# A change to a kernel

A Trainium2 kernel in raw Bass. Each change is traced through the code before it is run; then its result is given, and at the end why.

## The inputs

From the reference program:

~~~python
D_MODEL = 1024
BATCH = 1
SEQ = 256
DEPTH = 2
D_MIX = D_MODEL
D_RG = D_MIX // 2
RG_BLOCKS = 8
RG_BLOCK_W = D_RG // RG_BLOCKS
CONV_W = 4
RG_C = 8.0
GLA_HEADS = 4
GLA_VD = D_MIX - D_RG
GLA_KD = GLA_VD // 2
GLA_DK = GLA_KD // GLA_HEADS
GLA_DV = GLA_VD // GLA_HEADS
GLA_RANK = 16
GLA_TAU = 16.0
GLA_CHUNK = 64
D_IN = 2 * D_RG + 2 * GLA_KD + 2 * GLA_VD + GLA_RANK
D_FF = 2816
N_EXPERTS = 8
TOP_K = 2
N_DENSE = (DEPTH + 1) // 2
N_MOE = DEPTH // 2
EPS = 1e-6
DEPTH_2 = 1
GRID_W = 64
CTX_LEN = 256
HEAD_DIM = 64
A_HEADS = 4
R_HEADS = 4
R_DK = 64
R_DV = 128
A_QK = A_HEADS * 2 * HEAD_DIM
A_V = A_HEADS * 2 * HEAD_DIM
R_QK = R_HEADS * R_DK
R_V = R_HEADS * R_DV
D_IN_2 = 2 * A_QK + A_V + 2 * R_QK + 2 * R_V
D_MIX_2 = A_V + R_V
Q_BLOCK = 128
RET_CHUNK = 128
ROPE_BASE = 10000.0
N_EXPERTS_2 = 64
N_GROUPS = 8
TOPK_GROUPS = 4
TOP_K_2 = 8
D_EXPERT = D_MODEL // 4
D_SHARED = D_MODEL // 4
ROUTED_SCALE = 2.5
MOE_BLOCK = 128
NORM_EPS = 1e-6
_drawn_inputs = setup_inputs
def setup_inputs(seed=0):
    out = dict(first_inputs(seed))
    for name, value in second_inputs(seed + 1).items():
        if name != "x":
            out[name + "_2"] = value
    return out
def setup_inputs(seed=0):
    import zlib
    import numpy as np
    out = dict(_drawn_inputs(seed))
    spreads = {}
    factors = {'rg_ba': 31.975,
     'rg_bx': 6.36,
     'lambda_q2_2': 3.128,
     'lambda_k2_2': 8.0,
     'dattn_norm_g_2': 3.303,
     'ret_norm_g_2': 3.69}
    for name, (base, spread) in spreads.items():
        noise = np.random.default_rng([zlib.crc32(name.encode()), seed]).standard_normal(out[name].shape)
        drawn = base * np.exp(spread * noise) if base else spread * noise
        out[name] = __import__('jax').numpy.asarray(drawn.astype(out[name].dtype))
    for name, factor in factors.items():
        out[name] = (out[name] * factor).astype(out[name].dtype)
    return out
~~~

## The kernel

This version passes the check below. Parts that the changes do not touch are left out, as marked.

~~~python
from contextlib import ExitStack
import concourse.bass as bass
from concourse import mybir
F32 = mybir.dt.float32
U32 = mybir.dt.uint32
ALU = mybir.AluOpType
ACT = mybir.ActivationFunctionType
AX = mybir.AxisListType.X
P = 128
T = 256
TT = T // P
D = 1024
KD = D // P
CW = 256
RING = 9
# ... lines 16 to 18 left out
LAYERS = 2
RG = 512
CH = 64
NCH = T // CH
FF = 2816
# ... lines 24 to 30 stand in the diff
    0, 128, 256, 512, 768, 1024, 1152, 1408, 1664, 1668)
C_SU = C_IOTA + T
C_N = C_SU + P
V_ADAB, V_G1, V_G2 = 0, 48, 56
V_CONVW, V_CONVB, V_BA, V_BX, V_LAM, V_BG, V_GLAG, V_EXTRA = 64, 80, 84, 88, 92, 96, 98, 99
V_ROWS = 107
W_DG, W_RG, W_FG, W_C, W_CC = 64, 65, 66, 74, 82
# ... lines 38 to 72 left out
def build(nc, A, cst, rel, out):
    with ExitStack() as ctx:
        def sb(name, shape, dt=F32):
            return ctx.enter_context(nc.sbuf_tensor(name, shape, dt))
        sems = {}
        def sem(name):
            if name not in sems:
                sems[name] = ctx.enter_context(nc.semaphore(name))
            return sems[name]
        SLOT = KD * CW
        arena = sb("arena", [P, RING * SLOT + 11264 + 3 * 2048])
        TMP = arena[:, RING * SLOT:RING * SLOT + 11264]
        o3 = RING * SLOT + 11264
        mixf, Dretf, sqf = (arena[:, o3 + 2048 * n:o3 + 2048 * (n + 1)] for n in range(3))
        mixT = mixf.rearrange("p (k t) -> p k t", k=KD)
        Dret = Dretf.rearrange("p (h t) -> p h t", h=HEADS)
        sq = sqf.rearrange("p (k t) -> p k t", k=KD)
# ... lines 90 to 93 left out
        C = sb("C", [P, C_N])
        VT = sb("VT", [P, 3, P])
        VN = sb("VN", [P, 3, P])
        rstd = sb("rstd", [P, T])
        ffn_s = sb("ffn_s", [P, 2, T])
        ffn_a = sb("ffn_a", [P, 2, T])
# ... lines 100 to 110 left out
        meta = sb("meta", [P, 6, E2], mybir.dt.int32)
        ident = C[:, C_ID:C_ID + P]
        B = [ctx.enter_context(nc.psum_tensor(f"B{i}", [P, 512], F32)) for i in range(8)]
# ... lines 114 to 155 left out
        rope_t = ffn_a[:, :, :].rearrange("p b t -> p (b t)")
        heT = hflat[:, 2048:4096]
        Pe = ffn_g[:, 0:2, :]
        y1 = TMP[:, 0:KD * (A1 + T)].rearrange("p (k s) -> p k s", k=KD)
        w1s = TMP[:, 6144:6144 + 2 * (A1 + T)].rearrange("p (a s) -> p a s", a=TT)
        o2 = PAIR_SLOTS * SLOT
        first_round = dict(name="pair", P=ffn_g[:, 2, :], W=ffn_g[:, 3, :], heT=hflat[:, 2048:3072],
                           s=ffn_s[:, 0, :], a=ffn_a[:, 0, :], aw=ffn_g[:, 0:2, :].rearrange("p s t -> p (s t)"),
                           Y=hflat[:, 3072:4096])
        more_round = dict(name="more", P=arena[:, o2:o2 + 256], W=arena[:, o2 + 256:o2 + 512],
                          heT=arena[:, o2 + 512:o2 + 1536], s=ffn_s[:, 1, :], a=ffn_a[:, 1, :],
                          aw=arena[:, o2 + 1536:o2 + 2048], Y=arena[:, o2 + 2048:o2 + 3072])
        RT = TMP[:, 8192:]
        rank = rank_t[:, :, :]
        gts = small[:, 512:640].rearrange("p (a e) -> p a e", a=TT)
        msk = RT[:, 2304:2304 + 2 * E2].rearrange("p (a e) -> p a e", a=TT)
# ... lines 172 to 177 stand in the diff
        WIN2 = [1536, 1792, 2048, 2304, 512, 768, 1024, 1280, 0, 256, 2560, 2816]
        stream, uses, last_in = [], [0] * (RING + BESIDE), [None] * (RING + BESIDE)
        n_plain, next_slot, beside = [0], [0], range(RING, RING + BESIDE)
        def add(what, release, slot=None):
            if slot is None:
# ... lines 183 to 196 left out
        marks, base, tile0 = {}, {}, [0]
# ... lines 198 to 267 left out
        def ffn_weights(ph, s):
# ... lines 269 to 275 left out
            else:
                w1, w3, w2, c = A["exp_w1_2"][0][s], A["exp_w3_2"][0][s], A["exp_w2_2"][0][s], 0
# ... lines 278 to 281 left out
            return v1[:, :, bass.ts(c, CW)], v3[:, :, bass.ts(c, CW)], v2_[c]
        def slot_view(n):
            return arena[:, stream[n]["slot"] * SLOT:(stream[n]["slot"] + 1) * SLOT]
        def piece(n):
            return slot_view(n).rearrange("p (k f) -> p k f", k=KD)
        def piece_down(n):
            return slot_view(n).rearrange("p (k f) -> p k f", k=2)
        def arrived(eng, n, later=0):
            eng.wait_ge(piece_sem[stream[n]["slot"]], (later + stream[n]["use"]) * 16)
        def uses_per_expert(n):
            return 4 if stream[n]["slot"] < 6 else 3
# ... lines 293 to 298 stand in the diff
                p = stream[n]
                if p["free"] is not None:
                    name, value = p["free"]
                    sp.wait_ge(sem(name), value)
                if isinstance(p["what"], tuple):
                    ph, s, part = p["what"]
                    if ph == "f2":
                        s, part = 2 * s + part % 2, part // 2
                    dst = piece_down(n) if part == 2 else piece(n)
                    src = ffn_weights(ph, (s // STEPS1, s % STEPS1) if ph == "f1" else s)[part]
                else:
                    dst, src = piece(n), p["what"]
                sp.dma_start(dst, src).then_inc(piece_sem[p["slot"]], 16)
            def load_loop(ph, count, step):
                n0 = marks[ph][0]
                tiles = 2 * step(0, 0)[1]
                pieces = tiles // 2 * 3
                for n in range(n0, n0 + pieces):
                    load(n)
                with sp.Fori(1, count) as i:
                    for n in range(n0 + pieces, n0 + 2 * pieces):
                        name, value = stream[n]["free"]
                        sp.wait_ge(sem(name), i * tiles + (value - tiles))
                        part = (n - n0) % 3
# ... lines 323 to 328 stand in the diff
            for n in range(marks["win2"][0], marks["end"][0]):
                load(n)
            with sp.Fori(1, PAIRS // 2) as i:
                for n in range(marks["f2"][0], marks["end"][0]):
                    name, value = stream[n]["release"]
                    sp.wait_ge(sem(name), (i - 1) * 2 + value)
                    _, p, q = stream[n]["what"]
                    sp.dma_start(piece(n) if q < 4 else piece_down(n), ffn_weights("f2", i * 4 + (2 * p + q % 2))[q // 2])\
                      .then_inc(piece_sem[stream[n]["slot"]], 16)
            sp.wait_ge(sem("out_tile"), 2)
            sp.dma_start(out.rearrange("b (a p) d -> p (b a) d", p=P),
                         hflat[:, 0:2048].rearrange("p (a d) -> p a d", a=TT)).then_inc(sem("stored"), 16)
            sp.wait_ge(sem("stored"), 16)
        XN, CN = TMP[:, 0:2048], TMP[:, 2048:4096]
        @block.gpsimd
        def _(pool):
# ... lines 345 to 370 stand in the diff
            for k, name in enumerate(("lambda_q1_2", "lambda_k1_2", "lambda_q2_2", "lambda_k2_2")):
                pool.dma_start(small[:, 256 + 64 * k:320 + 64 * k],
                               A[name][0:1, :].to_broadcast([P, 64])).then_inc(sem("vec_in"), 16)
            def layer_weights(l):
                s = sem("small_w_in")
                pool.dma_start(wf[:], A["w_in"][l].rearrange("(k p) f -> p k f", p=P)[:, :, 2560:2576]).then_inc(s, 16)
                pool.dma_start(wg2[:], A["gla_wg2"][l]).then_inc(s, 16)
                for bd, name in ((wa_bd, "rg_wa"), (wx_bd, "rg_wx")):
                    for half in range(2):
                        src = A[name][l].rearrange("(c b) d e -> b d c e", b=2)[half]
                        pool.dma_start(bd[64 * half:64 * half + 64, :, 64 * half:64 * half + 64],
                                       src).then_inc(s, 16)
            pool.wait_ge(sem("pool_zero"), 2)
            layer_weights(0)
            pool.dma_start(router[:, :, 0:8], A["router_w"][0].rearrange("(k p) f -> p k f", p=P)).then_inc(sem("router_in"), 16)
# ... lines 386 to 388 left out
            pool.dma_start(router[:], A["router_w_2"][0].rearrange("(k p) f -> p k f", p=P)).then_inc(sem("router_in"), 16)
            pool.dma_start(small[:, 192:256], A["router_bias_2"][0:1, :].to_broadcast([P, 64])).then_inc(sem("router_in"), 16)
        def by_class(eng, c, body):
            for k, width in enumerate(CLASSES):
                with eng.If(c == k):
                    body(width)
        def load_meta(eng, row, e, most, least=0):
            return eng.value_load(meta[0:1, row, bass.ds(e, 1)], min_val=least, max_val=most)
        def further_rounds(eng, p, body):
            some = load_meta(eng, 0, p, 1)
            with eng.If(some == 1):
                for r in (3, 2):
                    flag = load_meta(eng, r, p, 1)
                    with eng.If(flag == 1):
                        body(load_meta(eng, 2 + r, p, 3 * PAIRS, 1), r)
                body(load_meta(eng, 1, p, 3 * PAIRS, 1), 1)
        def each_pair(eng, pair):
            pair(0, 0, 0, first=True)
            with eng.Fori(0, PAIRS // 2 - 1) as i:
# ... lines 408 to 414 stand in the diff
            def transpose_in(src, half):
                for k in range(KD):
                    last = nc.tensor.transpose(B[2 * half + k // 4][:, (k % 4) * P:(k % 4 + 1) * P],
                                               src[:, k * P:(k + 1) * P], ident)
                last.then_inc(sem("xin_ready"), 1)
            def ada_unit(n):
                name, u = units[n]
                pe.wait_ge(sem("ada_used"), unit_pieces_before(n + 1))
                for i in range(2):
                    for m in range(2):
                        o = 64 + 48 * i + 2 * u + m if name == "ada2" else 2 * (2 * u + i) + m
                        last = mm(B[7][:, o:o + 1], ffn_g[:, 2 * (n % 2) + i, m * P:(m + 1) * P], ones[:, 0:1],
# ... lines 427 to 434 stand in the diff
                arrived(pe, n)
                w = piece(n)
                for m in range(2):
                    dst = B[bank[m]][:, 0:width] if width > T else B[bank][:, m * T:(m + 1) * T]
                    for k in range(KD):
                        last = mm(dst, w[:, k, m * P:(m + 1) * P], rhs[:, k, 0:width],
                                  start=(k == 0), stop=(k == KD - 1))
                last.then_inc(sem("plain_used"), 1)
            def project_nat(n, bank, lhs):
                arrived(pe, n)
                w = piece(n)
                for a in range(len(lhs)):
                    for k in range(KD):
                        last = mm(B[bank[a // 2]][:, (a % 2) * CW:(a % 2 + 1) * CW], lhs[a](k), w[:, k, :],
                                  start=(k == 0), stop=(k == KD - 1))
                last.then_inc(sem("plain_used"), 1)
            def out_proj(name, banks, release):
                n0 = marks[name][0]
# ... lines 453 to 462 left out
            def mixer1(l):
# ... lines 464 to 468 left out
                n0 = marks[f"win{l}"][0]
# ... lines 470 to 515 left out
                for h in range(HEADS):
                    rows = slice(64 * (h % 2), 64 * (h % 2) + 64)
# ... lines 518 to 529 left out
                for b in range(2):
                    pe.wait_ge(sem("gla_sq_ready"), 2 * l + b + 1)
                    mm(B[b][:, :], ones[:], sqf[:, b * 512:(b + 1) * 512], start=True, stop=True).then_inc(sem("gla_ss_ready"), 1)
# ... lines 533 to 556 left out
            def up_tile(n, m, rhs, width, later=None, bank=4):
# ... lines 558 to 564 left out
                last.then_inc(sem("h_ready"), 1)
            def down_tile(n, m, a_value, width, first, last_tile, later=None):
                pe.wait_ge(sem("a_ready"), a_value)
# ... lines 568 to 570 left out
                for d in range(KD):
                    o = d * width
                    last = mm(B[o // 512][:, o % 512:o % 512 + width], w[:, m, d * P:(d + 1) * P],
                              ffn_a[:, m, 0:width], start=(first and o % 512 == 0), stop=last_tile,
                              skip_group_check=True)
                last.then_inc(sem("down_done"), 1)
            def dense(ph):
                starts, t0 = step_at[ph], base[ph]
# ... lines 579 to 581 left out
                for f in range(tiles):
# ... lines 583 to 587 left out
                    down_tile(starts[f // 2], f % 2, t0 + f + 1, T, f == 0, f + 1 == tiles)
# ... lines 589 to 591 left out
            def gather(g0, e, width):
                pe.wait_ge(sem("Pe_ready"), e + (g0 + 1))
                for half in range(2):
                    if width == 256 and half == 1:
                        pe.wait_ge(sem("heT_ready"), e * 2 + (2 * g0 + 1))
                    for kk in range(4):
                        k = 4 * half + kk
                        o = (half * 512 if width <= P else 0) + kk * width
                        for a in range(TT):
# ... lines 601 to 614 stand in the diff
                            later = lambda n: e * uses_per_expert(n) + i
                            av = e * (2 * STEPS1) + i * 6 + (t0 + 2 * s)
                            up_tile(n, 1, hh, width, later)
                            if first:
                                pe.wait_ge(sem("outs_read"), e + 2)
                            down_tile(n, 0, av + 1, width, first, False, later)
                            if not end:
                                up_tile(n + 3, 0, hh, width, later)
                            down_tile(n, 1, av + 2, width, False, end, later)
                        pe.wait_ge(sem("heT_ready"), e * 2 + 2)
                        up_tile(n0, 0, hh, width, lambda n: e * uses_per_expert(n))
                        for s in range(3):
                            step(s, first=(s == 0))
                        with pe.Fori(1, 3) as i:
                            for s in range(3):
                                step(s, i)
# ... lines 631 to 633 left out
            def pair_gather(b, v):
                pe.wait_ge(sem(b["name"] + "_P"), v)
                for half in range(2):
# ... lines 637 to 641 left out
                    last.then_inc(sem(b["name"] + f"_he{half}"), 1)
# ... lines 643 to 660 left out
            def pair_down(b, v, n, later):
# ... lines 662 to 664 left out
                for half in range(2):
# ... lines 666 to 670 left out
                    last.then_inc(sem(b["name"] + f"_y{half}"), 1)
# ... lines 672 to 706 left out
            def combine_slots(b0, blocks, y, ws):
                def turn(b):
                    if b:
                        pe.wait_ge(sem("block_in"), 2 * (b0 + b))
                    else:
                        pe.wait_ge(sem("outs_read"), E1 + 2)
                        pe.wait_ge(sem("w_kept"), E1)
# ... lines 714 to 727 left out
            def mixer2():
                n0 = marks["win2"][0]
# ... lines 730 to 757 left out
                for g in range(6):
                    if g >= 2:
                        pe.wait_ge(sem("rope_done"), g - 1)
                    for m in range(2):
                        src = [rq[:, m, :], rk[:, m, :], k2[:, m, T:], k2[:, 2 + m, T:], q2[:, m, :], q2[:, 2 + m, :]][g]
# ... lines 763 to 786 left out
                for b in range(2):
                    pe.wait_ge(sem("ret_sq"), b + 1)
                    mm(B[b][:, :], ones[:], sqf[:, b * 512:(b + 1) * 512], start=True, stop=True).then_inc(sem("ret_ss"), 1)
# ... lines 790 to 807 left out
            def ret_out(h):
# ... lines 809 to 817 left out
                for dr in range(2):
                    last = mm(dst, S2[r, h // 2, dr, :], qdec[r, dr, h // 2, :], start=False, stop=(dr == 1),
                              skip_group_check=True)
                last.then_inc(sem("ret_o"), 1)
            def att_T(g):
# ... lines 823 to 825 left out
                for c in range(4):
                    last = nc.tensor.transpose(B[4][:, c * P:(c + 1) * P], pex[:, g % 2, 0, c * P:(c + 1) * P], ident)
                last.then_inc(sem("aT_psum"), 1)
            def att_out(h):
                pe.wait_ge(sem("aT_ready"), 2 * h + 2)
                for c in range(4):
                    vt = [2, 3, 0, 1][c]
                    last = mm(B[5 + h // 2][:, (h % 2) * T:(h % 2 + 1) * T], v2[:, vt, h * P:(h + 1) * P],
                              paT[:, h % 2, c, :], start=(c == 0), stop=(c == 3))
                last.then_inc(sem("att_o"), 1)
                if h % 2:
                    pe.wait_ge(sem("att_sq"), h // 2 + 1)
                    mm(B[7][:, :], ones[:], sqf[:, (h // 2) * 512:(h // 2 + 1) * 512], start=True, stop=True).then_inc(sem("att_ss"), 1)
# ... lines 839 to 844 stand in the diff
            pe.wait_ge(sem("x_in"), 16)
            for a in range(TT):
                transpose_in(XN[:, a * D:(a + 1) * D], a)
            pe.wait_ge(sem("c_act"), 1)
# ... lines 849 to 853 left out
            for l in range(LAYERS):
# ... lines 855 to 878 left out
            pe.wait_ge(sem("outs_read"), E1 + 4)
# ... lines 880 to 884 left out
            for a in range(TT):
                for k in range(KD):
                    last = nc.tensor.transpose(B[2 * a + k // 4][:, (k % 4) * P:(k % 4 + 1) * P],
                                               xT[:, k, a * P:(a + 1) * P], ident)
                last.then_inc(sem("outT_ready"), 1)
        plain_at = {}
        for name in ("win0", "wout0", "win1", "wout1", "win2", "wout2"):
            plain_at[name] = marks[name][1]
        @block.scalar
        def _(act):
            fn = nc.scalar.activation
            count = [0]
            def link(ins):
                count[0] += 1
                ins.then_inc(sem("act_chain"), 1)
                act.wait_ge(sem("act_chain"), count[0])
            eps = small[:, 20:21]
            one = small[:, 21:22]
# ... lines 903 to 909 stand in the diff
                act.wait_ge(sem("h_ready"), value)
                fn(ffn_s[:, m, 0:width], B[4 + m][:, 0:width], ACT.Silu).then_inc(sem("s_ready"), 1)
            def dense(ph):
                for f in range(2 * len(step_at[ph])):
                    silu(f % 2, base[ph] + f + 1, T)
            def rows_of_h(l):
                for a in range(TT):
                    act.wait_ge(sem("hn_psum"), 2 * l + a + 1)
                    for half in range(2):
                        ins = fn(hn[:, a, half * 512:(half + 1) * 512], B[2 * a + half][:, :], ACT.Copy)
                    ins.then_inc(sem("outs_read"), 1)
            def keep_gathered(g0, e, width):
                for half in range(2):
                    act.wait_ge(sem("he_psum"), e * 2 + (2 * g0 + half + 1))
                    if width <= P:
                        ins = fn(heT[:, half * 4 * width:(half + 1) * 4 * width], B[6 + half][:, 0:4 * width], ACT.Copy)
                    else:
                        for b in range(2):
                            ins = fn(heT[:, half * 1024 + b * 512:half * 1024 + (b + 1) * 512], B[6 + b][:, :], ACT.Copy)
                    ins.then_inc(sem("heT_ready"), 1)
            def keep_outputs(y, value, start, width):
                act.wait_ge(sem("down_done"), value)
                per = 512 // width
                for b in range(KD // per):
                    ins = fn(y[:, b * per:(b + 1) * per, bass.ds(start, width)],
                             B[b][:, :].rearrange("p (k s) -> p k s", k=per), ACT.Copy)
                ins.then_inc(sem("outs_read"), 1)
            def experts1():
# ... lines 938 to 948 stand in the diff
                        keep_outputs(y1, e * (2 * STEPS1) + (t0 + 2 * STEPS1), start, width)
                    by_class(act, c, expert)
            def pair_keep_gathered(b, v):
                for half in range(2):
                    act.wait_ge(sem(b["name"] + f"_he{half}"), v)
                    fn(b["heT"][:, half * 512:(half + 1) * 512], B[5 + half][:, :], ACT.Copy).then_inc(sem(b["name"] + "_heT"), 1)
            def pair_silu(b, v):
                act.wait_ge(sem(b["name"] + "_h"), v)
                fn(b["s"], B[4][:, 0:CW], ACT.Silu).then_inc(sem(b["name"] + "_s"), 1)
            def pair_keep_outputs(b, v):
                act.wait_ge(sem(b["name"] + "_y0"), v)
                fn(b["Y"][:, 0:512], B[4][:, :], ACT.Copy).then_inc(sem(b["name"] + "_Y0"), 1)
            def experts2():
                f = first_round
                def pair(p, parity, later, first=False, last_one=False):
# ... lines 964 to 975 left out
            def combine_slots(b0, blocks):
                for b in range(blocks):
# ... lines 978 to 980 left out
                    fn(Yn[:, b % 2, 0:512], B[4][:, :], ACT.Copy).then_inc(sem("block_in"), 1)
            def mixer1(l):
                act.wait_ge(sem("flow_ready"), l + 1)
                fn(flT, B[4][0:16, 0:T], ACT.Copy).then_inc(sem("flT_ready"), 1)
                W = plain_at[f"win{l}"]
                for j in range(10):
# ... lines 987 to 1002 left out
                    if j == 1:
                        act.wait_ge(sem("lf_ready"), l + 1)
                        for m in range(2):
                            fn(tmp1[:, m * T:(m + 1) * T], B[5][:, m * T:(m + 1) * T], ACT.Abs,
                               bias=VT[:, l, V_BG + m:V_BG + m + 1]).then_inc(sem("act_chain"), 1)
# ... lines 1008 to 1013 left out
                    if j == 6:
                        for g in range(4):
                            act.wait_ge(sem("rgate_ready"), 4 * l + g + 1)
                            bank, dst, row, pair = ((4, rr, V_BA, 0), (5, rr, V_BA, 1), (6, ri, V_BX, 0), (4, ri, V_BX, 1))[g]
# ... lines 1018 to 1033 left out
                fn(kendn[:, :, :], B[4][:, :].rearrange("p (a f) -> p a f", a=2), ACT.Copy).then_inc(sem("kendn_done"), 1)
                for b in range(2):
                    act.wait_ge(sem("gla_o_ready"), 2 * l + b + 1)
                    fn(sqf[:, b * 512:(b + 1) * 512], B[2 + b][:, :], ACT.Square).then_inc(sem("gla_sq_ready"), 1)
# ... lines 1038 to 1047 left out
            def mixer2():
# ... lines 1049 to 1084 left out
                fn(S2[:, :, :, :], B[6][:, :].rearrange("p (h r v) -> p h r v", h=2, r=2), ACT.Copy).then_inc(sem("S2_ready"), 1)
                for b in range(2):
# ... lines 1087 to 1089 left out
                    fn(sqf[:, b * 512:(b + 1) * 512], B[2 + b][:, :], ACT.Square).then_inc(sem("ret_sq"), 1)
# ... lines 1091 to 1105 left out
            def att_copy(g):
# ... lines 1107 to 1110 left out
                fn(paT[:, h % 2, :, a * P:(a + 1) * P], B[4][:, :].rearrange("p (c t) -> p c t", c=4), ACT.Copy).then_inc(sem("aT_ready"), 1)
            def att_norm(b):
                act.wait_ge(sem("att_o"), 2 * b + 2)
                fn(sqf[:, b * 512:(b + 1) * 512], B[5 + b][:, :], ACT.Square).then_inc(sem("att_sq"), 1)
                act.wait_ge(sem("att_ss"), b + 1)
                fn(sqf[:, 1024 + b * 512:1024 + (b + 1) * 512], B[7][:, :], ACT.Sqrt, bias=eps, scale=1.0 / P).then_inc(sem("att_rms"), 1)
            act.dma_start(C[:], cst).then_inc(sem("const_in"), 16)
            act.dma_start(mixT[:, :, :].rearrange("p k t -> p (k t)"), rel).then_inc(sem("const_in"), 16)
            act.dma_start(XN.rearrange("p (a d) -> p a d", a=TT), A["x"].rearrange("b (a p) d -> p (b a) d", p=P)).then_inc(sem("x_in"), 16)
# ... lines 1120 to 1124 left out
            fn(sview[:, 1, :], VT[:, 2, W_CC:W_CC + 8], ACT.Silu).then_inc(sem("c_act"), 1)
# ... lines 1126 to 1133 left out
            act.wait_ge(sem("vec_in"), NVEC)
# ... lines 1135 to 1139 left out
            for h in range(HEADS):
                if h:
                    act.wait_ge(sem("D_ready"), h)
# ... lines 1143 to 1145 left out
                ins.then_inc(sem("Dexp_ready"), 1)
# ... lines 1147 to 1165 left out
            act.dma_start(CN.rearrange("p (a d) -> p a d", a=TT), A["ctx_2"].rearrange("b (a p) d -> p (b a) d", p=P)).then_inc(sem("ctx_in"), 16)
# ... lines 1167 to 1181 left out
            fn(RT[:, 0:128], B[7][:, 0:128], ACT.Sigmoid).then_inc(sem("top_exp"), 1)
# ... lines 1183 to 1189 left out
        def _(dve):
            V = nc.vector
            count = [0]
            def link(ins):
                count[0] += 1
                ins.then_inc(sem("dve_chain"), 1)
                dve.wait_ge(sem("dve_chain"), count[0])
            def done(ins, name, n):
                ins.then_inc(sem(name), 1)
                dve.wait_ge(sem(name), n)
# ... lines 1200 to 1245 left out
            def product(m, value, width):
                dve.wait_ge(sem("s_ready"), value)
                V.tensor_tensor(ffn_a[:, m, 0:width], ffn_s[:, m, 0:width], B[4 + m][:, T:T + width],
                                ALU.mult).then_inc(sem("a_ready"), 1)
# ... lines 1250 to 1255 left out
            def matrices(g0, e, ws, start):
# ... lines 1257 to 1261 left out
                iota = C[:, C_IOTA:C_IOTA + T]
                for a in range(TT):
                    ins = V.tensor_scalar(Pe[:, a, :], iota, rank[:, a, bass.ds(e, 1)], None, ALU.is_equal)
                ins.then_inc(sem("Pe_ready"), 1)
                if not isinstance(e, int):
                    dve.wait_ge(sem("w_kept"), e + g0)
                for a in range(TT):
                    ins = V.tensor_scalar(ws[:, a, bass.ds(start, T)], iota, rank[:, a, bass.ds(e, 1)],
                                          gts[:, a, bass.ds(e, 1)], ALU.is_equal, ALU.mult)
# ... lines 1271 to 1279 stand in the diff
                    by_class(dve, c, body)
                matrices(0, 0, w1s, load_meta(dve, 1, 0, A1))
                with dve.Fori(0, E1 - 1) as e:
                    start = load_meta(dve, 1, e + 1, A1)
                    matrices(0, e + 1, w1s, start)
                    tiles(e)
                tiles(E1 - 1)
            def pair_places(b, e, r):
                iota = C[:, C_IOTA + HALF * r:C_IOTA + HALF * (r + 1)]
                for a in range(TT):
                    for x in range(2):
                        o = a * P + HALF * x
                        ins = V.tensor_scalar(b["P"][:, o:o + HALF], iota, rank[:, a, bass.ds(e + x, 1)], None, ALU.is_equal)
                ins.then_inc(sem(b["name"] + "_P"), 1)
            def pair_gates(b, e, r):
                iota = C[:, C_IOTA + HALF * r:C_IOTA + HALF * (r + 1)]
# ... lines 1296 to 1331 left out
            def combine_slots(b0, blocks):
                for b in range(blocks):
# ... lines 1334 to 1337 left out
                    V.tensor_copy(PTs[:, b % 2, :], B[6][:, 0:T]).then_inc(sem("block_in"), 1)
            def places(l, E):
                for a in range(TT):
                    link(V.tensor_tensor_scan(mskx[:, a, 0:E], C[:, C_UP:C_UP + 1].to_broadcast([P, E]), msk[:, a, 0:E], 0.0,
                                              ALU.mult, ALU.add))
                    ins = V.tensor_tensor(mskx[:, a, 0:E], mskx[:, a, 0:E], msk[:, a, 0:E], ALU.subtract)
                    link(ins) if a == 0 else done(ins, "mask_ready", l + 1)
# ... lines 1345 to 1352 stand in the diff
                    c2 = RT[:, 0:E].rearrange("p (n x) -> p n x", x=2)
                    link(V.tensor_tensor(most.unsqueeze(2), c2[:, :, 0:1], c2[:, :, 1:2], ALU.max))
                    for r in (1, 2, 3):
                        link(V.tensor_scalar(more if r == 1 else flag, most, float(HALF * r), None, ALU.is_gt))
                        link(V.tensor_copy(meta[:, 0 if r == 1 else r, 0:PAIRS], more if r == 1 else flag))
                        if r > 1:
                            link(V.tensor_tensor(more, more, flag, ALU.add))
                    link(V.tensor_tensor_scan(flag, C[:, C_UP:C_UP + 1].to_broadcast([P, PAIRS]), more, 0.0,
                                              ALU.mult, ALU.add))
                    link(V.tensor_copy(meta[:, 1, 0:PAIRS], flag))
                    for r in (2, 3):
                        link(V.tensor_scalar(meta[:, 2 + r, 0:PAIRS], flag, 1.0 - r, None, ALU.add))
                for a in range(TT):
                    link(V.scalar_tensor_tensor(out=rank[:, a, 0:E], in0=B[7][:, (2 + a) * E:(3 + a) * E], scalar=1.0,
                                                in1=msk[:, a, 0:E], op0=ALU.add, op1=ALU.mult))
# ... lines 1368 to 1375 left out
            def add_mix(name, nth, banks, v):
# ... lines 1377 to 1383 left out
                dve.wait_ge(sem("x_part"), 4 * nth + 4)
            def mixer1(l):
# ... lines 1386 to 1436 left out
                for n in range(NCH - 1):
                    src = B[5 + n % 2][:, (n // 2) * T:(n // 2 + 1) * T].rearrange("p (a v) -> p a v", a=2)
# ... lines 1439 to 1457 left out
            def softplus():
# ... lines 1459 to 1474 left out
                for dr in range(2):
                    for pr in range(2):
                        for hh in range(2):
                            r = slice(64 * hh, 64 * hh + 64)
# ... lines 1479 to 1491 stand in the diff
                idx = RT[:, 32:48].bitcast(U32).rearrange("p (a e) -> p a e", a=2)
                link(V.tensor_copy(lg, B[7][:, 0:16].rearrange("p (a e) -> p a e", a=2)))
                for a in range(TT):
                    link(V.max(top[:, a, :], lg[:, a, :]))
# ... lines 1496 to 1503 left out
                for a in range(TT):
                    g = gts[:, a, 0:8]
                    t8, u8 = RT[:, 64:72], RT[:, 72:80]
# ... lines 1507 to 1548 left out
            def mixer2():
# ... lines 1550 to 1572 left out
                for h in range(HEADS):
# ... lines 1574 to 1576 left out
                    V.tensor_tensor(sD[:, h % 2, :], B[h % 2][:, :], Dret[:, h, :], ALU.mult).then_inc(sem("sD_ready"), 1)
# ... lines 1578 to 1622 left out
            done(V.tensor_copy(VT[:, 2, 0:W_ROWS], B[6][:, 2 * P:2 * P + W_ROWS]), "vec_done", 1)
            link(V.tensor_copy(small[:, 0:4], VT[:, 0, V_LAM:V_LAM + 4]))
            link(V.tensor_copy(small[:, 4:8], VT[:, 1, V_LAM:V_LAM + 4]))
            V.tensor_copy(small[:, 22:23], small[:, 20:21]).then_inc(sem("small_set"), 1)
            dve.wait_ge(sem("vec_in"), NVEC)
# ... lines 1628 to 1630 left out
                link(V.tensor_tensor(v, v, w, ALU.mult))
                link(V.tensor_reduce(small[:, 184 + k:185 + k], v, AX, ALU.add))
            V.tensor_copy(small[:, 22:23], small[:, 20:21]).then_inc(sem("lam_dot"), 1)
            softplus()
            dve.wait_ge(sem("lam_exp"), 1)
# ... lines 1636 to 1645 stand in the diff
                scale_cols(V_G2, l, l, 32, gcol_f)
                norm(2 * l, xT[:, :, :], lambda k: hT1[:, k, :], gcol, modc[:, l, 0:8])
                mixer1(l)
                norm(2 * l + 1, xT[:, :, :], lambda k: hT1[:, k, :], gcol_f, modc[:, l, 24:32])
                if l == 0:
                    dense("f0")
                    add_ffn("down_done", base["f0"] + 22, 1, 0)
                    modulation(1, 1, 0, ADA_UNITS + F0_UNITS)
                    modulation(2, 2, 64, ADA_UNITS + F0_UNITS)
                else:
                    top2_gates()
                    places(0, E1)
# ... lines 1658 to 1689 left out
def kernel(**inputs):
# ... lines 1691 to 1695 left out
    arrays, A = {}, {}
    for name in _INS:
# ... lines 1698 to 1701 left out
        A[name] = nc.dram_tensor(f"in_{name}", a.shape, F32, kind="ExternalInput").ap()
# ... lines 1703 to 1711 left out
~~~

## The check

Each version is built for the chip and then run in the instruction-level simulator with its race detector on. The run must end, and the outputs must be finite and agree with the reference within bounds. A version can fail by a data race, a semaphore race, a deadlock, NaN or inf, wrong values, a read of memory that it has not written, or a refusal by the build. The simulator fills memory that was never written with NaN and refuses most reads of bytes that still belong to an earlier tile.

## Change 1, to the kernel above

~~~diff
--- before.py
+++ after.py
@@ -24,7 +24,7 @@
 EPS = 1e-6
 LAM_INIT = 0.2
 HEADS = 4
-CLASSES = (128, 256)
+CLASSES = (64, 128, 256)
 E1, STEPS1, A1 = 8, FF // CW, 2 * T
 E2, PAIRS, HALF = 64, 32, 64
 C_ID, C_ROT, C_COS, C_SIN, C_SCAN, C_CAUS, C_UP, C_DOWN, C_TOK, C_IOTA = (
@@ -172,6 +172,8 @@
         mskx = RT[:, 2432:2432 + 2 * E2].rearrange("p (a e) -> p a e", a=TT)
         Yn = heT.rearrange("p (b d) -> p b d", b=2)
         PTs = ffn_g[:, 2:4, :]
+        ns, na = (v[:, :, :].rearrange("p b t -> p (b t)") for v in (ffn_s, ffn_a))
+        naT = PTs.rearrange("p b t -> p (b t)")
         def cols(w, c0):
             return w.rearrange("(k p) f -> p k f", p=P)[:, :, c0:c0 + CW]
         WIN1 = [1024, 1280, 0, 256, 1536, 1792, 2048, 2304, 512, 768]
@@ -293,6 +295,9 @@
         def unit_pieces_before(n):
             return sum(len(p) for p in unit_pieces[:n])
         block = ctx.enter_context(nc.Block())
+        def rows(eng, l, row, ap):
+            n = ap.shape[0]
+            eng.dma_start(VN[row:row + n, l, :], ap).then_inc(sem("vec_in" if l == 2 else "layer_vec_in"), 16)
         @block.sync
         def _(sp):
             def load(n):
@@ -323,6 +328,18 @@
                         dst = piece_down(n) if part == 2 else piece(n)
                         sp.dma_start(dst, ffn_weights(ph, step(i, (n - n0 - pieces) // 3)[0])[part])\
                           .then_inc(piece_sem[stream[n]["slot"]], 16)
+            for l in range(LAYERS):
+                rows(sp, l, V_ADAB, A["ada_b"][l].rearrange("(a p) -> a p", p=P))
+                rows(sp, l, V_G1, A["norm_mix_g"][l].rearrange("(a p) -> a p", p=P))
+                rows(sp, l, V_G2, A["norm_ffn_g"][l].rearrange("(a p) -> a p", p=P))
+                rows(sp, l, V_CONVW, A["rg_conv_w"][l].rearrange("w (a p) -> (w a) p", p=P))
+                rows(sp, l, V_CONVB, A["rg_conv_b"][l].rearrange("(a p) -> a p", p=P))
+                rows(sp, l, V_BA, A["rg_ba"][l].rearrange("(a p) -> a p", p=P))
+                rows(sp, l, V_BX, A["rg_bx"][l].rearrange("(a p) -> a p", p=P))
+                rows(sp, l, V_LAM, A["rg_lambda"][l].rearrange("(a p) -> a p", p=P))
+                rows(sp, l, V_BG, A["gla_bg"][l].rearrange("(a p) -> a p", p=P))
+                rows(sp, l, V_GLAG, A["gla_norm_g"][l].rearrange("(a p) -> a p", p=P))
+                rows(sp, l, V_EXTRA, (A["c"][0] if l == 0 else A["final_g"]).rearrange("(a p) -> a p", p=P))
             for n in range(marks["f1"][0]):
                 load(n)
             load_loop("f1", E1, lambda i, s: ((i, s), STEPS1))
@@ -345,26 +362,11 @@
             nc.gpsimd.memset(ones[:], 1.0).then_inc(sem("ones_ready"), 1)
             nc.gpsimd.memset(wa_bd[:], 0.0).then_inc(sem("pool_zero"), 1)
             nc.gpsimd.memset(wx_bd[:], 0.0).then_inc(sem("pool_zero"), 1)
-            def rows(l, row, ap):
-                n = ap.shape[0]
-                pool.dma_start(VN[row:row + n, l, :], ap).then_inc(sem("vec_in"), 16)
-            for l in range(LAYERS):
-                rows(l, V_ADAB, A["ada_b"][l].rearrange("(a p) -> a p", p=P))
-                rows(l, V_G1, A["norm_mix_g"][l].rearrange("(a p) -> a p", p=P))
-                rows(l, V_G2, A["norm_ffn_g"][l].rearrange("(a p) -> a p", p=P))
-                rows(l, V_CONVW, A["rg_conv_w"][l].rearrange("w (a p) -> (w a) p", p=P))
-                rows(l, V_CONVB, A["rg_conv_b"][l].rearrange("(a p) -> a p", p=P))
-                rows(l, V_BA, A["rg_ba"][l].rearrange("(a p) -> a p", p=P))
-                rows(l, V_BX, A["rg_bx"][l].rearrange("(a p) -> a p", p=P))
-                rows(l, V_LAM, A["rg_lambda"][l].rearrange("(a p) -> a p", p=P))
-                rows(l, V_BG, A["gla_bg"][l].rearrange("(a p) -> a p", p=P))
-                rows(l, V_GLAG, A["gla_norm_g"][l].rearrange("(a p) -> a p", p=P))
-                rows(l, V_EXTRA, (A["c"][0] if l == 0 else A["final_g"]).rearrange("(a p) -> a p", p=P))
             for row, name in ((V_ADAB, "ada_b_2"), (V_G1, "norm1_g_2"), (V_G2, "norm2_g_2"),
                               (W_DG, "dattn_norm_g_2"), (W_RG, "ret_norm_g_2"), (W_C, "c_2")):
-                rows(2, row, A[name][0].rearrange("(a p) -> a p", p=P))
-            rows(2, W_FG, A["final_norm_g_2"].rearrange("(a p) -> a p", p=P))
-            rows(2, W_CC, A["c_ctx_2"].rearrange("(a p) -> a p", p=P))
+                rows(pool, 2, row, A[name][0].rearrange("(a p) -> a p", p=P))
+            rows(pool, 2, W_FG, A["final_norm_g_2"].rearrange("(a p) -> a p", p=P))
+            rows(pool, 2, W_CC, A["c_ctx_2"].rearrange("(a p) -> a p", p=P))
             for k, name in enumerate(("ret_decay_fwd_2", "ret_decay_bwd_2")):
                 pool.dma_start(small[:, 8 + 4 * k:12 + 4 * k],
                                A[name][0:1, :].to_broadcast([P, 4])).then_inc(sem("vec_in"), 16)
@@ -408,7 +410,7 @@
                 pair(i * 2 + 1, 1, i)
                 pair(i * 2 + 2, 0, i + 1)
             pair(PAIRS - 1, 1, PAIRS // 2 - 1, last_one=True)
-        NVEC = 16 * (2 * 11 + 8 + 6)
+        NVEC, NVEC_LAYERS = 16 * (8 + 6), 16 * 2 * 11
         @block.tensor
         def _(pe):
             mm = nc.tensor.matmul
@@ -427,8 +429,9 @@
                                   start=True, stop=True)
                 last.then_inc(sem("ada_psum"), 1)
             def norm(n, bank=6):
-                pe.wait_ge(sem("sq_ready"), n + 1)
                 for k in range(KD):
+                    if k % 4 == 0:
+                        pe.wait_ge(sem("sq_ready"), 2 * n + 1 + k // 4)
                     last = mm(B[bank][:, 0:T], ones[:], sq[:, k, :], start=(k == 0), stop=(k == KD - 1))
                 last.then_inc(sem("ss_ready"), 1)
             def project_T(n, bank, rhs, width=T):
@@ -601,14 +604,61 @@
                             last = mm(B[6 + o // 512][:, o % 512:o % 512 + width], hn[:, a, k * P:(k + 1) * P],
                                       Pe[:, a, 0:width], start=(a == 0), stop=(a == 1))
                     last.then_inc(sem("he_psum"), 1)
+            def narrow_expert(e):
+                n0, t0 = marks["f1"][0], base["f1"]
+                turn0 = load_meta(pe, 2, e, E1 * STEPS1, 1)
+                nth = load_meta(pe, 3, e, E1, 1)
+                halves = [(x, slice(HALF * x, HALF * (x + 1))) for x in range(2)]
+                def up(s, later):
+                    n = n0 + 3 * s
+                    for part in range(2):
+                        arrived(pe, n + part, later(n + part))
+                        for k in range(KD):
+                            for x, r in halves:
+                                last = mm(B[4 + s % 3][r, part * T:part * T + P], heT[:, k * HALF:(k + 1) * HALF],
+                                          piece(n + part)[:, k, x * P:(x + 1) * P], start=(k == 0), stop=(k == KD - 1))
+                        last.then_inc(sem("h_ready"), 1)
+                def step(s, i=0, first=False, end=False):
+                    n = n0 + 3 * s
+                    later = lambda n: e * uses_per_expert(n) + i
+                    if not end:
+                        up(s + 1, later)
+                    pe.wait_ge(sem("a_ready"), e * (2 * STEPS1) + i * 6 + (t0 + 2 * s + 2))
+                    o = P * (s % 3)
+                    nc.tensor.transpose(B[7][:, 0:P], na[:, o:o + P], ident).then_inc(sem("narrow_turned"), 1)
+                    if first:
+                        pe.wait_ge(sem("outs_read"), e + 2)
+                    pe.wait_ge(sem("narrow_aT"), turn0 + i * 3 + s)
+                    arrived(pe, n + 2, later(n + 2))
+                    for m in range(2):
+                        for x, r in halves:
+                            last = mm(B[0][r, :], naT[:, o + HALF * m:o + HALF * (m + 1)],
+                                      piece_down(n + 2)[:, m, x * 512:(x + 1) * 512],
+                                      start=(first and m == 0), stop=end, skip_group_check=True)
+                        last.then_inc(sem("down_done"), 1)
+                pe.wait_ge(sem("heT_ready"), e * 2 + 2)
+                up(0, lambda n: e * uses_per_expert(n))
+                for s in range(3):
+                    step(s, first=(s == 0))
+                with pe.Fori(1, 3) as i:
+                    for s in range(3):
+                        step(s, i)
+                for s in range(9, STEPS1):
+                    step(s, end=(s + 1 == STEPS1))
+                pe.wait_ge(sem("narrow_out"), nth)
+                for j in range(4):
+                    last = nc.tensor.transpose(B[1][:, j * P:(j + 1) * P], ns[:, j * P:(j + 1) * P], ident)
+                last.then_inc(sem("narrow_outT"), 1)
             def experts1():
                 n0, t0 = marks["f1"][0], base["f1"]
                 pe.wait_ge(sem("outs_read"), 2)
                 pe.wait_ge(sem("meta_ready"), 1)
                 with pe.Fori(0, E1) as e:
-                    c = load_meta(pe, 0, e, 1)
+                    c = load_meta(pe, 0, e, 2)
                     def expert(width):
                         gather(0, e, width)
+                        if width == HALF:
+                            return narrow_expert(e)
                         hh = lambda k: heT[:, k * width:(k + 1) * width]
                         def step(s, i=0, first=False, end=False):
                             n = n0 + 3 * s
@@ -839,6 +889,7 @@
                     pe.wait_ge(sem("att_rms"), h // 2 + 1)
             pe.wait_ge(sem("const_in"), 32)
             pe.wait_ge(sem("vec_in"), NVEC)
+            pe.wait_ge(sem("layer_vec_in"), NVEC_LAYERS)
             for l, n in ((0, V_ROWS), (1, V_ROWS), (2, W_ROWS)):
                 last = nc.tensor.transpose(B[6][:, l * P:l * P + n], VN[0:n, l, :], ident[0:n, 0:n])
             last.then_inc(sem("vec_ready"), 1)
@@ -903,7 +954,9 @@
             def norm(n, src):
                 if n >= 1:
                     act.wait_ge(sem("h_norm"), n)
-                fn(sq[:, :, :], src, ACT.Square).then_inc(sem("sq_ready"), 1)
+                for half in range(2):
+                    k = slice(4 * half, 4 * half + 4)
+                    fn(sq[:, k, :], src[:, k, :], ACT.Square).then_inc(sem("sq_ready"), 1)
                 act.wait_ge(sem("ss_ready"), n + 1)
                 fn(rstd[:], B[6][:, 0:T], ACT.Sqrt, bias=eps, scale=1.0 / D).then_inc(sem("rms_ready"), 1)
             def silu(m, value, width):
@@ -938,11 +991,31 @@
                 act.wait_ge(sem("meta_ready"), 1)
                 t0 = base["f1"]
                 fn(small[:, 19:20], small[:, 20:21], ACT.Silu)
+                def narrow_expert(e, start):
+                    nth = load_meta(act, 3, e, E1, 1)
+                    def silus(s, i=0):
+                        act.wait_ge(sem("h_ready"), e * (2 * STEPS1) + i * 6 + (t0 + 2 * s + 2))
+                        for half in range(2):
+                            o = HALF * half
+                            fn(ns[:, P * (s % 3) + o:P * (s % 3) + o + HALF], B[4 + s % 3][:, o:o + HALF],
+                               ACT.Silu).then_inc(sem("s_ready"), 1)
+                    with act.Fori(0, 3) as i:
+                        for s in range(3):
+                            silus(s, i)
+                    for s in range(9, STEPS1):
+                        silus(s)
+                    act.wait_ge(sem("down_done"), e * (2 * STEPS1) + (t0 + 2 * STEPS1))
+                    fn(ns, B[0][:, :], ACT.Copy).then_inc(sem("narrow_out"), 1)
+                    act.wait_ge(sem("narrow_outT"), nth)
+                    fn(y1.rearrange("p (x j) s -> p j x s", x=2)[:, :, :, bass.ds(start, HALF)],
+                       B[1][:, :].rearrange("p (j x s) -> p j x s", j=4, x=2), ACT.Copy).then_inc(sem("outs_read"), 1)
                 with act.Fori(0, E1) as e:
-                    c = load_meta(act, 0, e, 1)
+                    c = load_meta(act, 0, e, 2)
                     start = load_meta(act, 1, e, A1)
                     def expert(width):
                         keep_gathered(0, e, width)
+                        if width == HALF:
+                            return narrow_expert(e, start)
                         with act.Fori(0, STEPS1) as s:
                             for m in range(2):
                                 silu(m, e * (2 * STEPS1) + s * 2 + (t0 + m + 1), width)
@@ -1271,9 +1344,27 @@
                 ins.then_inc(sem("w_kept"), 1)
             def experts1():
                 t0 = base["f1"]
+                def narrow_expert(e):
+                    turn0 = load_meta(dve, 2, e, E1 * STEPS1, 1)
+                    def step(s, i=0):
+                        o = P * (s % 3)
+                        dve.wait_ge(sem("s_ready"), e * (2 * STEPS1) + i * 6 + (t0 + 2 * s + 2))
+                        for half in range(2):
+                            h = HALF * half
+                            V.tensor_tensor(na[:, o + h:o + h + HALF], ns[:, o + h:o + h + HALF],
+                                            B[4 + s % 3][:, T + h:T + h + HALF], ALU.mult).then_inc(sem("a_ready"), 1)
+                        dve.wait_ge(sem("narrow_turned"), turn0 + i * 3 + s)
+                        V.tensor_copy(naT[:, o:o + P], B[7][:, 0:P]).then_inc(sem("narrow_aT"), 1)
+                    with dve.Fori(0, 3) as i:
+                        for s in range(3):
+                            step(s, i)
+                    for s in range(9, STEPS1):
+                        step(s)
                 def tiles(e):
-                    c = load_meta(dve, 0, e, 1)
+                    c = load_meta(dve, 0, e, 2)
                     def body(width):
+                        if width == HALF:
+                            return narrow_expert(e)
                         with dve.Fori(0, STEPS1) as s:
                             for m in range(2):
                                 product(m, e * (2 * STEPS1) + s * 2 + (t0 + m + 1), width)
@@ -1345,8 +1436,16 @@
                 dve.wait_ge(sem("places_psum"), l + 1)
                 cnt, first = B[7][:, 0:E], B[7][:, E:2 * E]
                 if l == 0:
-                    link(V.tensor_scalar(meta[:, 0, 0:E], cnt, float(CLASSES[0]), None, ALU.is_gt))
+                    big, narrow, nth = RT[:, 0:E], RT[:, 64:64 + E], RT[:, 72:72 + E]
+                    link(V.tensor_scalar(big, cnt, float(CLASSES[0]), None, ALU.is_gt))
+                    link(V.tensor_scalar(narrow, big, -1.0, 1.0, ALU.mult, ALU.add))
+                    link(V.scalar_tensor_tensor(out=meta[:, 0, 0:E], in0=cnt, scalar=float(CLASSES[1]), in1=big,
+                                                op0=ALU.is_gt, op1=ALU.add))
                     link(V.tensor_copy(meta[:, 1, 0:E], first))
+                    link(V.tensor_tensor_scan(nth, C[:, C_UP:C_UP + 1].to_broadcast([P, E]), narrow, 0.0,
+                                              ALU.mult, ALU.add))
+                    link(V.tensor_scalar(meta[:, 2, 0:E], nth, float(STEPS1), 1.0 - STEPS1, ALU.mult, ALU.add))
+                    link(V.tensor_copy(meta[:, 3, 0:E], nth))
                 else:
                     most, flag, more = RT[:, 64:96], RT[:, 96:128], RT[:, 128:160]
                     link(V.tensor_copy(RT[:, 0:E], cnt))
@@ -1479,13 +1578,12 @@
                             h = 2 * pr + hh
                             link(V.tensor_copy(small[r, 80 + 2 * dr + pr:81 + 2 * dr + pr], small[r, 72 + 4 * dr + h:73 + 4 * dr + h]))
                 V.tensor_copy(small[:, 22:23], small[:, 20:21]).then_inc(sem("lg_ready"), 1)
-            def decays():
-                for h in range(HEADS):
-                    dve.wait_ge(sem("Dexp_ready"), h + 1)
-                    ef, eb = TMP[:, 4096:4608], TMP[:, 4608:5120]
-                    link(V.tensor_tensor(ef, ef, mixT[:, 4:6, :].rearrange("p k t -> p (k t)"), ALU.mult))
-                    link(V.tensor_tensor(eb, eb, mixT[:, 6:8, :].rearrange("p k t -> p (k t)"), ALU.mult))
-                    done(V.tensor_tensor(Dret[:, h, :], ef, eb, ALU.add), "D_ready", h + 1)
+            def decays(h):
+                dve.wait_ge(sem("Dexp_ready"), h + 1)
+                ef, eb = TMP[:, 4096:4608], TMP[:, 4608:5120]
+                link(V.tensor_tensor(ef, ef, mixT[:, 4:6, :].rearrange("p k t -> p (k t)"), ALU.mult))
+                link(V.tensor_tensor(eb, eb, mixT[:, 6:8, :].rearrange("p k t -> p (k t)"), ALU.mult))
+                done(V.tensor_tensor(Dret[:, h, :], ef, eb, ALU.add), "D_ready", h + 1)
             def top2_gates():
                 dve.wait_ge(sem("logits_ready"), 1)
                 lg, top, idx, idf = (RT[:, 16 * n:16 * n + 16].rearrange("p (a e) -> p a e", a=2) for n in range(4))
@@ -1636,10 +1734,11 @@
             link(V.tensor_tensor(small[:, 188:189], small[:, 186:187], small[:, 187:188], ALU.subtract))
             link(V.tensor_scalar(small[:, 188:189], small[:, 188:189], LAM_INIT, None, ALU.add))
             link(V.tensor_scalar(small[:, 189:190], VT[:, 2, W_DG:W_DG + 1], 1.0 - LAM_INIT, None, ALU.mult))
-            decays()
             dve.wait_ge(sem("c_act"), 1)
             for n in range(ADA_UNITS):
                 ada_unit(n)
+                if n < HEADS:
+                    decays(n)
             modulation(0, 1, 0, ADA_UNITS)
             for l in range(LAYERS):
                 scale_cols(V_G1, l, l, 8, gcol)
~~~

### Trace

1. Hunks in order.
 - `CLASSES` gains 64, so class 0 is narrow.
 - `ns`, `na`, `naT` become flat views of `ffn_s`, `ffn_a` and `ffn_g[:, 2:4]`.
 - `rows` moves outward; SP issues 22 vector loads on `layer_vec_in`, and pool keeps layer 2 on `vec_in`.
 - `NVEC` is split in two.
 - `norm` waits `sq_ready` twice.
 - PE `narrow_expert` uses B0, B1, B4 to B7, `narrow_turned`, `narrow_aT`, `narrow_out` and `narrow_outT`.
 - ACT and DVE get matching bodies.
 - `places` fills meta rows 0 to 3.
 - `decays(h)` is interleaved with `ada_unit(n)`.

2. Vector loads. Pool increments `vec_in` for 6+2 layer-2 rows, 2 decays and 4 lambdas: 14, and `NVEC = 16 * (8 + 6)`. SP sends 11 per layer, matching `16 * 2 * 11`. Rows 0–48, 56, 64, 80, 84, 88, 92, 96, 98, 99 and 107 cover all `V_ROWS`. PE transposes `VN` only after both waits. ACT and DVE still wait `vec_in`, which covers the pool's `small` loads; VT reaches them through the PE transpose. `rows` inside PE's mixer1 is a local slice and does not disturb the outer function.

3. `sq_ready`. Norm n now raises it from 2n to 2n+2; PE waits 2n+1 at k=0 and 2n+2 at k=4. For n=3 that is 7 and 8. Both halves are separate column blocks of `sq`. The next overwrite still waits `h_norm`. Another waiter on this name could sit in left-out lines; none is printed.

4. `places` values. `big` = cnt>64 and `meta[0]` = (cnt>128)+big, giving 0, 1 or 2. `narrow` = 1−big, and `nth` is an inclusive count through the same scan form used for PAIRS. Row 2 is 11·nth−10: 1, 12, 23, up to 78, within the 88 bound. A leading wide expert holds −10, but rows 2 and 3 are loaded only under class 0, where nth≥1. Scratch RT[64:80] is DVE scratch of `top2_gates`, and `link` orders every step. The mixed PSUM and SBUF input has one PSUM tensor, which is allowed.

5. Gather at width 64. Half 0 fills B6 columns 0:256 and half 1 fills B7; `keep_gathered` copies 256 each to heT offsets 0 and 256, so chunk k sits at 64k, as `heT[:, k * HALF:...]` expects. `up(0)` follows `heT_ready` at 2e+2, so B6 and B7 are free.

6. `up` arithmetic. lhsT is [128,64], rhs [128,128], output 64 rows at partition 0 or 64. Row x·64+slot, column j means f = 128x+j. Does `start` for x=1 damage the x=0 sum? On the Trainium skill's PSUM page the zero region is bank × quadrants written; rows 0:64 and 64:128 are separate quadrants. Part 1 (columns 256:384) clears only bits of finished part 0, never data. A group check that ignores partitions would object to two open groups without `skip_group_check`; the Trainium skill gives no such check, and the printed lines show none.

7. Transpose and down. `na` transposed gives B7[j, 64x+slot]; `naT[:, o+64m:...]` is thus rows f=128m+j, matching `piece_down(n + 2)[:, m, ...]`. B0 row 64x+slot, column c means d=512x+c. `start` holds at m=0 for both x, each in its own quadrants, and m=1 accumulates.

8. Output. Transposing ns block j puts d=512x+128j+p on partition p, column 64x+slot; so k=4x+j, exactly `"p (x j) s -> p j x s"`. The output has three free dims. Does writing 64 columns rather than 128 leave y1 holes? Two picks for each of 256 tokens give 512 slots packed by `first`; each narrow expert has at most 64, so every real slot is covered, and the last block reaches at least 512.

9. Counts per expert: h_ready 2 per step (one per part), s_ready, a_ready and down_done 2 per step, 22 each; outs_read 1, heT_ready 2. These equal the wide totals, so later waits in either class line up. Piece indices: step(2,i) calls `up(3, later)`, n0+9 with +i, the wide code's own prefetch; step 8 (i=2) reaches use +3, step 9 continues to n0+27. `up` at s=10 is skipped by `end`. The releases of pieces are partly left out; both parts finish by h_ready 2s+2, and the down piece by down_done 2s+2.

10. Reuse across three slots. Could `up(s+3)` hit bank 4+s%3 while ACT or DVE reads it? It is issued in step s+2, after step s+1 waited its a_ready, which is after product s. ns slot: silu s+3 needs h_ready of that same `up`. na slot: DVE waited `narrow_turned` for step s. B7: PE waits `narrow_aT` before the next transpose. naT slot: DVE writes step s+3 after `narrow_turned` of s+3, and that transpose sits behind down(s) on PE, whose matmuls complete in program order. ACT and DVE never share a bank at once: product waits both silu halves. Trips s=0, s=5 and s=10 all fit; for s=10 the slot is 1 and B5.

11. Expert boundaries. ACT's copy of B0 over ns waits the last down_done, which is behind `narrow_aT`, so DVE is done with ns. PE's ns reads finish before `narrow_outT`, which ACT waits before outs_read. The next expert touches B0 and B1 after `outs_read` e+2. B6 was last read at step 8, B4 at 9, B5 at 10; PE has waited a_ready for each. Wide then narrow: the first h_ready follows the wide downs, so ffn_s and ffn_a are free. `naT` aliases the ada staging and later PTs; PE orders the former, and the first narrow copy waits on a PE transpose.

12. Hang test. PE: up(s+1), wait a(s), transpose, wait aT(s), down. DVE step s needs only silu s and turned(s); ACT needs only h(s). No cycle, including the tail, where ACT waits the final down and PE then waits `narrow_out`.

13. `decays(h)`. ACT's exp h waits D_ready h, now delayed behind ada unit h. Does an early ada unit need ACT work after that loop? `c_act` is set before the Dexp loop. PE, up to the printed part, needs x_in and c_act, among others. The body of DVE `ada_unit` is left out, so nothing is asserted there. `ADA_UNITS` must be at least 4; layer 0's modulation (6·1024 columns, 512 per unit) needs 12 units. The decay buffers TMP[4096:5120] lie off XN and CN, and Dret is used only in mixer2.

14. Weighing. No printed line produces a fault. The riskiest new accesses are the reused naT slot, closed by `dve.wait_ge(sem("narrow_turned"), turn0 + i * 3 + s)`, and the interleaved groups in one bank, closed by quadrant separation. Remaining doubt lies in the unseen ada body and the group check. The forecast is a pass.

Verdict before the run: it passes the check (chance of passing: 77 in 100).

### Result

The version passed the check.

## Why change 1 passed

A near version failed with a data race:

~~~text
PsumBankConflict: PSUM bank conflict (core 0): DVE READ(B4) and the earlier Activation READ(B4) both use PSUM bank 4, partitions 0-31, and nothing orders them: the earlier instruction is Activation instruction #175 and engine DVE is only synchronized with Activation instructions through #174.
Prior Instruction I-6862 : ACT Activation out=[dt.float32@ffn_s_set+64:[[512, 128], [1, 64]]] in=[dt.float32@B4_set+64:[[512, 128], [1, 64]], 0, 1, 0] func=ActivationFunctionType.Silu  update:S[s_ready]++1
[cut]
~~~

From that version to this one:

~~~diff
--- before.py
+++ after.py
@@ -1349,7 +1349,7 @@
                     def step(s, i=0):
                         o = P * (s % 3)
+                        dve.wait_ge(sem("s_ready"), e * (2 * STEPS1) + i * 6 + (t0 + 2 * s + 2))
                         for half in range(2):
                             h = HALF * half
-                            dve.wait_ge(sem("s_ready"), e * (2 * STEPS1) + i * 6 + (t0 + 2 * s + 1 + half))
                             V.tensor_tensor(na[:, o + h:o + h + HALF], ns[:, o + h:o + h + HALF],
                                             B[4 + s % 3][:, T + h:T + h + HALF], ALU.mult).then_inc(sem("a_ready"), 1)
~~~

The riskiest place is the PSUM bank that ACT and DVE both read. In one step, PE puts the w1 product in `B[4 + s % 3]` columns 0:128 and the w3 product in columns 256:384. ACT runs Silu on the first range in two halves, and DVE multiplies by the second range in two halves. The columns are disjoint, but the bank and partitions are shared. The Trainium skill's PSUM page says that two engines may not access one bank × quadrant at once, two reads included.

The passing version closes this with one wait before DVE's loop: `dve.wait_ge(sem("s_ready"), ... 2 * s + 2))`. Both Silu halves are then complete before the first product reads the bank.

The near version waited inside the loop for `2 * s + 1 + half`, so half 0 started after one Silu. Its message fits exactly: the Activation reads `B4_set+64` and writes `ffn_s_set+64`, 64 wide, which is the second half in slot 0. DVE was synchronized only through instruction #174, one before #175.

In the other direction, ACT's next Silu in that bank needs `h_ready` of `up(s+3)`. PE issues that after its `a_ready` wait for both products of step s+1, which follow those of step s on DVE.

On a chip. No chip run of this version is shown, and a pass in the simulator leaves that open.

The trace in hindsight. The forecast was right. Step 10 decided it: "ACT and DVE never share a bank at once: product waits both silu halves" is the exact line whose loosening failed in the near version. One detail is false: in step 13, `D_ready` reaches h in `decays(h - 1)`, so ACT's exp h is delayed behind `ada_unit(h - 1)`, not ada unit h; the argument there does not depend on it. Recounted: 14 loads on `vec_in`, 22 on `layer_vec_in`; 2816 / 256 = 11 steps, 22 increments per expert; row 2 runs from 1 to 78; the last step is s=10, bank B5.

The result settles for this run the doubt in step 6 about a group check, and the one in step 13 about `ada_unit`. Step 13's 12 units was a guess, since the definition of `ADA_UNITS` is left out. Step 3's other waiters, step 8's packing by `first` and step 9's piece releases also rested partly on left-out lines.

To carry over. When ACT's and DVE's work on one PSUM bank is split into halves, check that each DVE read is ordered against every ACT read of that bank and partitions, not only against the half whose data it needs.
